# A change to a kernel

A Trainium2 kernel in Tile. Each change is traced through the code before it is run; then its result is given, and at the end why.

## The inputs

From the reference program:

~~~python
D_MODEL = 1024
BATCH = 1
SEQ = 256
DEPTH = 1
HEAD_DIM = 64
ROT_DIM = HEAD_DIM // 4
ROPE_THETA = 500000.0
QBLK = 128
DA_HEADS = 4
DA_V_DIM = 2 * HEAD_DIM
DA_QK_W = DA_HEADS * 2 * HEAD_DIM
DA_V_W = DA_HEADS * DA_V_DIM
DIL_PAIRS = ((128, 1), (512, 4), (2048, 16))
DIL_GROUPS = len(DIL_PAIRS)
DIL_HEADS = 8
DIL_W = DIL_HEADS * HEAD_DIM
IN_COLS = 2 * DA_QK_W + DA_V_W + 3 * DIL_GROUPS * DIL_W + 2 * D_MODEL
N_EXPERTS = 32
TOP_K = 4
D_FF = D_MODEL
SWIGLU_ALPHA = 1.702
SWIGLU_LIMIT = 7.0
MOE_BLK = 128
DN_ALPHA = (2 * DEPTH) ** 0.25
DN_BETA = (8 * DEPTH) ** -0.25
EPS = 1e-5
kernel_name = "hybrid_diffattn_dilated_moe_deepnorm"
_drawn_inputs = setup_inputs
def setup_inputs(seed: int = 0) -> dict:
    key = jax.random.key(seed)
    ks = jax.random.split(key, 24)
    f32 = jnp.float32
    L = DEPTH
    def nrm(k, shape, scale):
        return jax.random.normal(k, shape, f32) * scale
    return {
        "x": nrm(ks[0], (BATCH, SEQ, D_MODEL), 1.0),
        "w_in": nrm(ks[1], (L, D_MODEL, IN_COLS), D_MODEL ** -0.5),
        "b_gate": nrm(ks[2], (L, 2 * D_MODEL), 0.02),
        "lam_q1": nrm(ks[3], (L, HEAD_DIM), 0.1),
        "lam_k1": nrm(ks[4], (L, HEAD_DIM), 0.1),
        "lam_q2": nrm(ks[5], (L, HEAD_DIM), 0.1),
        "lam_k2": nrm(ks[6], (L, HEAD_DIM), 0.1),
        "subln_g": 1.0 + nrm(ks[7], (L, DA_V_DIM), 0.02),
        "w_oa": nrm(ks[8], (L, DA_V_W, D_MODEL), DA_V_W ** -0.5),
        "w_ob": nrm(ks[9], (L, DIL_W, D_MODEL), DIL_W ** -0.5),
        "w_o": nrm(ks[10], (L, D_MODEL, D_MODEL), DN_BETA * D_MODEL ** -0.5),
        "ln1_g": 1.0 + nrm(ks[11], (L, D_MODEL), 0.02),
        "ln1_b": nrm(ks[12], (L, D_MODEL), 0.02),
        "w_router": nrm(ks[13], (L, D_MODEL, N_EXPERTS), D_MODEL ** -0.5),
        "b_router": nrm(ks[14], (L, N_EXPERTS), 0.01),
        "w_gu": nrm(ks[15], (L, N_EXPERTS, D_MODEL, 2 * D_FF), D_MODEL ** -0.5),
        "b_gu": nrm(ks[16], (L, N_EXPERTS, 2 * D_FF), 0.02),
        "w_down": nrm(ks[17], (L, N_EXPERTS, D_FF, D_MODEL), DN_BETA * D_FF ** -0.5),
        "b_down": nrm(ks[18], (L, N_EXPERTS, D_MODEL), 0.02),
        "ln2_g": 1.0 + nrm(ks[19], (L, D_MODEL), 0.02),
        "ln2_b": nrm(ks[20], (L, D_MODEL), 0.02),
    }
def setup_inputs(seed=0):
    import zlib
    import numpy as np
    out = dict(_drawn_inputs(seed))
    spreads = {}
    factors = {'b_gate': 7.744,
     'lam_q1': 4.492,
     'lam_k1': 3.65,
     'lam_q2': 8.0,
     'subln_g': 5.358,
     'b_router': 4.492,
     'b_gu': 8.0,
     'b_down': 6.44,
     'ln2_g': 2.835,
     'ln2_b': 2.949}
    for name, (base, spread) in spreads.items():
        noise = np.random.default_rng([zlib.crc32(name.encode()), seed]).standard_normal(out[name].shape)
        drawn = base * np.exp(spread * noise) if base else spread * noise
        out[name] = __import__('jax').numpy.asarray(drawn.astype(out[name].dtype))
    for name, factor in factors.items():
        out[name] = (out[name] * factor).astype(out[name].dtype)
    return out
~~~

## The kernel

This version passes the check below. Parts that the changes do not touch are left out, as marked.

~~~python
from contextlib import ExitStack
import concourse.bass as bass
import concourse.tile as tile
from concourse import mybir
from concourse._compat import with_exitstack
F32 = mybir.dt.float32
F32R = mybir.dt.float32r
BF = mybir.dt.bfloat16
I32 = mybir.dt.int32
U32 = mybir.dt.uint32
AF = mybir.ActivationFunctionType
OP = mybir.AluOpType
AX = mybir.AxisListType
PSUM = bass.MemoryType.PSUM
T = 256
D = 1024
NE = 32
ALPHA = 2.0 ** 0.25
EPS = 1e-5
LAMBDA_INIT = 0.2
NEG = -1e30
BLOCKS = {2: (64, 64), 3: (64, 64)}
BLOCKS.update({_r: (64,) for _r in (0, 1, *range(4, 18))})
BLOCKS.update({_r: (32,) for _r in range(18, NE)})
_by = {"d": [2, 3], "l": list(range(4, 18)), "s": list(range(18, NE))}
SCHED = [(r, BLOCKS[r]) for r in [0, 1] + [_by[x].pop(0) for x in "sssdsssdssllsllsllslllslllslls"]]
NST = 2
SEQUENCE = [(j, c) for j in (0, 1) for c in (0, 1)] + [(0, 4), (0, 5), (1, 2), (1, 3), (1, 4), (1, 5)]
SEQUENCE[2:2] = [(0, 2), (0, 3)]
for _j in range(2, NE):
    _out = [(_j - 1, 4), (_j - 1, 5)] if _j > 2 else []
    _end = [(_j, 2), (_j, 3)]
    SEQUENCE += [(_j, 0), (_j, 1)] + (_out + _end if _j < NE - 1 else _end + _out)
SEQUENCE += [(NE - 1, 4), (NE - 1, 5)]
RESIDUAL = 10
SLOT = 4112
AHEAD, PITCH = 3, 12
PARTS = (3, 6, 7, 8, 10, 12)
FILLS = [(5, 6, 1), (11, 7, 1), (12, 3, 1), (13, 2, 1), (17, 6, 1), (18, 1, 1), (18, 6, 1)]
DIL = """77 s00; 79 n00 s01; 81 n01; 82 s10; 83 t0; 84 n10 u0 s11; 86 n11 s20; 88 t1 n20 s21; 89 u1; 90 n21 s30;
    92 n30 s31; 94 n31; 98 o0; 99 t2; 100 u2 o1; 101 t3; 102 u3 o2; 103 o3"""
VCS = (("a", 0), ("a", 2), ("a", 4), ("a", 6)), (("a", 0), ("a", 0), ("v", 0), ("v", 0))
POOLS = (82, 85, 88, 91, 94, 95, 97, 99)
C_ID, C_IO = 0, 128
C_KEY, C_POS, C_CAP, C_IOE, C_FOLD = 256, 288, 320, 352, 384
C_KEYC, C_ECOL, C_NH = 416, 417, 418
C_IO32, C_SUM = 419, 547
NCONST = 611
C_TRI, C_CC, C_SS = 0, 128, 160
NFIRST = 192
@with_exitstack
def layer(ctx: ExitStack, tc: tile.TileContext, x_tok, x_t, wmix, b_gate, lam, subln, ln, lnc, w_r, b_r, *rest):
    nc = tc.nc
    EW = rest[0:4] + rest[8:10]
    more, mask0, w_mixed, (b_down, consts, first, masks, out) = rest[4], rest[5], rest[6:8] + rest[10:12], rest[12:]
    def bcast(ap):
        return bass.AP(tensor=ap.tensor, offset=ap.offset, ap=[[0, 128]] + [list(a) for a in ap.ap])
    cp = ctx.enter_context(tc.tile_pool(name="cp", bufs=1, side="left"))
    ringa = ctx.enter_context(tc.tile_pool(name="ringa", bufs=3, side="left"))
    xp = ctx.enter_context(tc.tile_pool(name="xp", bufs=1, side="right"))
    gp = ctx.enter_context(tc.tile_pool(name="gp", bufs=1, side="right"))
    xw = [ringa.tile([128, 4, 768], F32, tag="slot", name="xw") for _ in range(2)]
    for k0, k1 in ((0, 1), (1, 2), (2, 4), (4, 6), (6, 8)):
        nc.sync.dma_start(xw[k0 // 4][:, k0 % 4:k0 % 4 + k1 - k0], x_t[:, k0:k1])
    x1 = xp.tile([128, 2, D], F32)
    def wchunk(i):
        w = ringa.tile([128, SLOT], F32, tag="slot", name="w")
        nc.sync.dma_start(w[:, 0:4096], wmix[i - 1] if i < 16 else w_mixed[i - 16])
        return w
    wch = {1: wchunk(1)}
    cst = cp.tile([128, NCONST], F32)
    nc.sync.dma_start(cst[:, 0:C_IO32], consts)
    nc.sync.dma_start(cst[:, C_IO32:], more)
    ident = cst[:, C_ID:C_ID + 128]
    mhalf = cst[:, C_NH:C_NH + 1]
    lrow = cp.tile([32, 128], F32)
    nc.sync.dma_start(lrow, ln)
    tri = cp.tile([128, 128], BF)
    ones = cp.tile([128, 128], BF)
    man = ctx.enter_context(tc.manual_schedule())
    nc.vector.memset(ones, 1.0)
    mix = ExitStack()
    att = ExitStack()
    mp = mix.enter_context(tc.tile_pool(name="mp", bufs=1, side="right"))
    ws = mix.enter_context(tc.tile_pool(name="ws", bufs=4, side="right"))
    att2 = ExitStack()
    early = ctx.enter_context(tc.tile_pool(name="ringe", bufs=1, side="left"))
    ytile = gp.tile([128, SLOT], F32R, tag="g0", name="ytile")
    g4 = gp.tile([128, SLOT], F32, tag="g1", name="vgates")[:, 0:4096].rearrange("p (i f) -> p i f", i=2)
    ap = att.enter_context(tc.tile_pool(name="ap", bufs=1, side="left"))
    sc = att2.enter_context(tc.tile_pool(name="sc", bufs=2, side="right"))
    ps1s = ExitStack()
    ps1 = ps1s.enter_context(tc.tile_pool(name="ps1", bufs=1, space=PSUM))
    cs1 = ap.tile([128, NFIRST], F32)
    nc.sync.dma_start(cs1, first)
    msk = ap.tile([128, 896], F32)
    nc.sync.dma_start(msk[:, 0:256], mask0)
    nc.sync.dma_start(msk[:, 256:], masks)
    lamt = ap.tile([128, 4, 64], F32, name="lamt")
    slg = ap.tile([128, 128], F32, name="slg")
    nc.sync.dma_start(lamt.rearrange("p a d -> p (a d)"), bcast(lam))
    nc.sync.dma_start(slg, bcast(subln))
    def small(shape, name):
        return ws.tile(shape, F32, name=name, bufs=1)
    wr = small([128, 8, NE], "wr")
    brow = small([128, NE], "brow")
    csr = small([128, NE], "csr")
    wrg = small([128, 8, NE], "wrg")
    lg = small([128, 2, NE], "lg")
    lts = small([128, 128], "lts")
    eq = small([128, 2, 4, NE], "eq")
    bc = mp.tile([128, D], F32, tag="bc", name="bgate")
    def slots8(names, n):
        return [mp.tile([128, 2064], F32R, tag=f"a{i}", name=x)[:, 0:2048].rearrange("p (k t) -> p k t", k=n)
                for i, x in enumerate(names)]
    xh, xl = slots8(("xh", "xl"), 8)
    def split(h, l, src, engine=nc.vector):
        nc.scalar.copy(h, src)
        engine.tensor_tensor(l, src, h.bitcast(F32), op=OP.subtract)
    warm = ps1.tile([128, 128], F32, tag="s", name="warm", bufs=2)
    for i in range(31):
        nc.tensor.matmul(warm, ones, ones, start=i == 0, stop=i == 30)
    lsum = cp.tile([128, 4], F32)
    waiting = []
    def step(f):
        f()
        for d in waiting:
            d[0] -= 1
        due = [d for d in waiting if d[0] <= 0]
        waiting[:] = [d for d in waiting if d[0] > 0]
        for d in due:
            d[1]()
    def later(delay, f):
        waiting.append([delay, f])
    def drain():
        while waiting:
            waiting.pop(0)[1]()
    CH = [0, 1, 2, 3, 4, 6, 7, 9, 10, 5, 8, 11, 12, 16, 13, 14, 15, 17, 18, 19]
    SEQ = []
    for i in CH:
        SEQ += [(i, k, 0) for k in range(8)] if i < 16 else [(i, k, c) for c in range(2) for k in range(4)]
    parts, made = {}, [0]
    def fresh():
        h = ws.tile([128, 512], F32R, tag="wh", name="wh")
        l = ws.tile([128, 512], F32R, tag="wl", name="wl")
        return h, l
    def ahead(n):
        while made[0] < min(n, len(SEQ)):
            i, k, c = SEQ[made[0]]
            made[0] += 1
            if i == 0:
                split(xh[:, k], xl[:, k], xw[k // 4][:, k % 4, 0:T])
            if (i, c) == (19, 0):
                if k == 0:
                    w3.append(gp.tile([128, SLOT], F32R, tag="g1", name="w3"))
                hl = [w3[0][:, (2 * k + u) * 512:(2 * k + u) * 512 + 512] for u in range(2)]
            else:
                hl = fresh()
            if i == 0:
                src = xw[k // 4][:, k % 4, T:]
            elif i < 16:
                src = wch[i][:, k * 512:k * 512 + 512]
            else:
                src = wch[i][:, c * 2048 + k * 512:c * 2048 + k * 512 + 512]
            split(*hl, src, nc.gpsimd if made[0] - 1 in POOLS else nc.vector)
            parts[i, k, c] = hl
    w3 = []
    def tile_of(x, t):
        return x[..., t * 128:t * 128 + 128]
    def turn_of(x, t):
        return x[:, t:T:2]
    def classes(x):
        return x.rearrange("p (t c i) -> p c i t", t=2, c=4)
    def three(o, ah, al, hl, k, t, first, last, of=tile_of):
        h, l = of(ah[:, k], t), of(al[:, k], t)
        n = 0
        for o in o if isinstance(o, tuple) else (o,):
            cs = slice(n, n + o.shape[1])
            n = cs.stop
            nc.tensor.matmul(o, h, hl[0][:, cs], start=first, stop=False)
            nc.tensor.matmul(o, h, hl[1][:, cs], start=False, stop=False)
            nc.tensor.matmul(o, l, hl[0][:, cs], start=False, stop=last)
    def run(i, k, c, acc, ah, al, ka, first, last, of=tile_of):
        p = CH.index(i)
        s_ = SEQ.index((i, k, c)) % 8
        if s_ == (1 if p else 5) and p + 2 < len(CH):
            wch[CH[p + 2]] = wchunk(CH[p + 2])
        ahead(8 * p + s_ + 1 + AHEAD)
        def f():
            for t in range(2):
                three(acc[t], ah, al, parts[i, k, c], ka, t, first, last, of)
        step(f)
        for hook in hooks.get((p, s_), ()):
            hook()
    hooks = {}
    def at(p, s_, f):
        hooks.setdefault((p, s_), []).append(f)
    def proj(i, of=turn_of):
        acc = [ps1.tile([128, 512], F32, tag="acc", name="acc", bufs=4) for _ in range(2)]
        for k in range(8):
            run(i, k, 0, acc, xh, xl, k, k == 0, k == 7, of)
        return acc
    def proj_qk(i):
        acc = proj(i)
        stage[0] += 1
        q = qs[:, stage[0] % 2]
        for t in range(2):
            nc.scalar.copy(q[:, t], acc[t])
        qv = q.rearrange("p t (h e) -> p t h e", e=64)
        qT = ap.tile([128, 4, T], F32, tag="qkT", name="qT", bufs=6)
        def flip(t):
            p = ps1.tile([128, 4, 128], F32, tag="tp", name="tp", bufs=2)
            for c in range(4):
                nc.tensor.transpose(p[:, c], q[:, t, c * 128:c * 128 + 128], ident)
            nc.vector.tensor_copy(qT[:, :, t * 128:t * 128 + 128], p)
        for t in range(2):
            ra = ap.tile([128, 8, 16], F32, tag="ra", name="ra", bufs=2)
            rb = ap.tile([128, 8, 16], F32, tag="rb", name="rb", bufs=2)
            cc = cs1[:, C_CC + 16 * t:C_CC + 16 * t + 16][:, None, :].to_broadcast([128, 8, 16])
            s0 = cs1[:, C_SS + 16 * t:C_SS + 16 * t + 8][:, None, :].to_broadcast([128, 8, 8])
            s1 = cs1[:, C_SS + 16 * t + 8:C_SS + 16 * t + 16][:, None, :].to_broadcast([128, 8, 8])
            nc.gpsimd.tensor_tensor(ra, qv[:, t, :, 0:16], cc, op=OP.mult)
            nc.gpsimd.tensor_tensor(rb[:, :, 0:8], qv[:, t, :, 8:16], s0, op=OP.mult)
            nc.gpsimd.tensor_tensor(rb[:, :, 8:16], qv[:, t, :, 0:8], s1, op=OP.mult)
            nc.gpsimd.tensor_tensor(qv[:, t, :, 0:16], ra, rb, op=OP.add)
            later(3 + 2 * t, lambda t=t: flip(t))
        return qT
    def proj_v(i):
        acc = proj(i)
        v = vs[:, i > 2]
        for t in range(2):
            nc.scalar.copy(v[:, t], acc[t])
        return v
    def proj_vc(i, g):
        acc = proj(i, tile_of)
        for t in range(2):
            for u in range(2):
                eng, delay = VCS[g][2 * t + u]
                def out(t=t, u=u):
                    copy = nc.vector.tensor_copy if eng == "v" else nc.scalar.copy
                    copy(vc[g * 64:g * 64 + 64, 2 * t + u], acc[t][u * 64:u * 64 + 64])
                if delay:
                    later(delay, out)
                else:
                    out()
    def y_tile(i):
        return ytile[:, i * 2048:i * 2048 + 2048].rearrange("p (u k t) -> p u k t", u=2, k=4)
# ... lines 248 to 253 left out
    def lambdas():
        scr = ap.tile([128, 64], F32, tag="ya", name="scr", bufs=2)
        for j in range(2):
            nc.vector.tensor_tensor_reduce(scr, lamt[:, 2 * j], lamt[:, 2 * j + 1], scale=1.0, scalar=0.0,
                                           op0=OP.mult, op1=OP.add, accum_out=lsum[:, j:j + 1])
        nc.scalar.activation(lsum[:, 0:2], lsum[:, 0:2], AF.Exp)
        nc.vector.tensor_scalar(lsum[:, 2:3], lsum[:, 0:1], lsum[:, 1:2], LAMBDA_INIT, op0=OP.subtract, op1=OP.add)
        nc.vector.tensor_scalar(neglam, lsum[:, 2:3], -1.0, None, op0=OP.mult)
        nc.vector.tensor_scalar(slg, slg, 1.0 - LAMBDA_INIT, None, op0=OP.mult)
        nc.vector.tensor_copy(tri, cs1[:, C_TRI:C_TRI + 128])
    def head(h):
        e = sc.tile([128, 2, 384], F32, tag="e", name="e", bufs=2)
        st = sc.tile([128, 16], F32, tag="st", name="st")
        of, MASK = (slice(0, 128), slice(128, 384)), (msk[:, 256:384], msk[:, 0:256])
        def scores():
            s = [ps1.tile([128, 384], F32, tag="s", name="s", bufs=2) for _ in range(2)]
# ... lines 270 to 283 left out
        def difference():
            nc.vector.reciprocal(st[:, 12:16], st[:, 8:12])
            nc.vector.tensor_scalar(st[:, 14:16], st[:, 14:16], neglam, None, op0=OP.mult)
            for t in range(2):
                nc.vector.tensor_scalar(e[:, 1, of[t]], e[:, 1, of[t]], st[:, 14 + t:15 + t], None, op0=OP.mult)
                nc.vector.scalar_tensor_tensor(e[:, 0, of[t]], e[:, 0, of[t]], st[:, 12 + t:13 + t], e[:, 1, of[t]],
                                               op0=OP.mult, op1=OP.add)
        aT = sc.tile([128, 3, 128], F32, tag="pT", name="aT", bufs=2)
        yn = ap.tile([128, 2, 128], F32, tag="ya", name="yn", bufs=2)
        sq = sc.tile([128, 8], F32, tag="sq", name="sq")
        o = []
        def flip():
            p = ps1.tile([128, 3, 128], F32, tag="tp", name="tp", bufs=2)
            for k in range(3):
                nc.tensor.transpose(p[:, k], e[:, 0, k * 128:k * 128 + 128], ident)
            nc.scalar.copy(aT, p)
        def values():
            o.append(ps1.tile([128, 2, 128], F32, tag="s", name="o", bufs=2))
            for t in range(2):
                for k in range(1 + t):
                    nc.tensor.matmul(o[0][:, t], aT[:, t + k], va[:, k, h * 128:h * 128 + 128], start=k == 0, stop=k == t)
            for t in range(2):
                nc.scalar.activation(yn[:, t], o[0][:, t], AF.Square, accum_out=sq[:, t:t + 1])
        def norm():
            nc.vector.tensor_scalar(sq[:, 2:4], sq[:, 0:2], 1.0 / 128, EPS, op0=OP.mult, op1=OP.add)
            nc.gpsimd.tensor_tensor(sq[:, 4:6], sq[:, 2:4], mhalf.to_broadcast([128, 2]), op=OP.pow)
        def scaled():
            for t in range(2):
                nc.vector.scalar_tensor_tensor(yn[:, t], o[0][:, t], sq[:, 4 + t:5 + t], slg, op0=OP.mult, op1=OP.mult)
        def back():
            p = ps1.tile([128, 2, 128], F32, tag="tp", name="tp", bufs=2)
            for t in range(2):
                nc.tensor.transpose(p[:, t], yn[:, t], ident)
            split(ya[:, 0, h], ya[:, 1, h], p.rearrange("p a b -> p (a b)"))
# ... lines 318 to 321 left out
    SLOTS = ["e", "b", "b", "c", A, G0, A, A, "d", G1]
    NS = len(SLOTS)
    ITEMS = list(SEQUENCE)
    NORM = next(i for i in range(6 * (NE - 4), len(ITEMS)) if i % NS == SLOTS.index(G0))
    ITEMS.insert(NORM, "norm")
    chunks, src = {}, {}
    def slot(i, n):
        if i >= NORM + NS:
            i = NORM + 1 + (i - NORM - NS) % (NS - 1)
        s_ = SLOTS[i % NS]
        pool, tag = (rings[s_], "slot") if isinstance(s_, str) else s_
        return pool.tile([128, SLOT], F32, tag=tag, name="w")[:, 0:n]
    def sources(j, idx):
        if j < NST:
            return [e[j] for e in EW]
        e = bass.ds(nc.sync.value_load(idx, min_val=0, max_val=NE - 1), 1)
        return [w[e].rearrange("o p f -> (o p) f") for w in EW]
    filled, rings, ring = [0], {"e": early}, ExitStack()
    def pool(name, bufs, side, st=ring):
        return st.enter_context(tc.tile_pool(name=name, bufs=bufs, side=side, reuse_waits="tile"))
    def scores_done():
        att.close()
        rings["b"] = pool("ringb", 2, "left")
# ... lines 345 to 365 left out
        at(p, s_, lambda n=n: [fill() for _ in range(n)])
# ... lines 367 to 370 left out
    OFE = (slice(0, 256), slice(256, 640))
    def dilated_s(c, t):
        if t == 0:
            dil[c] = (sc.tile([128, 2, 640], F32, tag="e", name="ed", bufs=2),
                      sc.tile([128, 16], F32, tag="std", name="std", bufs=3))
        e, st = dil[c]
        n = 128 + 128 * t
        ss = [ps1.tile([128, n + 128], F32, tag="s", name="s", bufs=2) for _ in range(2)]
# ... lines 379 to 394 left out
    def dilated_n(c, t):
        e, st = dil[c]
        nc.vector.reciprocal(st[:, 12 + 2 * t:14 + 2 * t], st[:, 8 + 2 * t:10 + 2 * t])
        for j in range(2):
            nc.vector.tensor_scalar(e[:, j, OFE[t]], e[:, j, OFE[t]], st[:, 12 + 2 * t + j:13 + 2 * t + j], None,
                                    op0=OP.mult)
    def flips(c, js, ks):
        p = ps1.tile([128, len(js), len(ks), 128], F32, tag="tp", name="tp", bufs=2)
        for i, j in enumerate(js):
            for u, k in enumerate(ks):
                nc.tensor.transpose(p[:, i, u], dil[c][0][:, j, k * 128:k * 128 + 128], ident)
        to = dil[c, "T"][:, js[0]:js[-1] + 1, ks[0]:ks[-1] + 1]
        if js == (1,):
            nc.vector.tensor_copy(to, p)
        else:
            nc.scalar.copy(to, p)
    def dilated_t(c):
        dil[c, "T"] = sc.tile([128, 2, 5, 128], F32, tag="pT", name="eT", bufs=2)
        flips(c, (0, 1), (0, 1))
        flips(c, (0,), (2, 3, 4))
    def dilated_u(c):
        flips(c, (1,), (2, 3, 4))
    def dilated_o(c):
# ... lines 418 to 420 left out
        o = ps1.tile([128, 2, 128], F32, tag="s", name="o", bufs=2)
# ... lines 422 to 432 left out
    lncol = cp.tile([128, 2, 8], F32, name="lncol")
    def inputs():
        nc.sync.dma_start(bc, bcast(b_gate[0:D]))
        nc.sync.dma_start(x1, x_tok)
        nc.sync.dma_start(wr, w_r)
        nc.sync.dma_start(lncol, lnc)
        nc.sync.dma_start(brow, bcast(b_r))
    def router_sums():
        nc.gpsimd.tensor_tensor(wrg, wr, lncol[:, 0][:, :, None].to_broadcast([128, 8, NE]), op=OP.mult)
        p = ps1.tile([2, NE], F32, tag="s", name="gb", bufs=2)
# ... lines 443 to 446 left out
        def rows():
            p = ps1.tile([128, 2, NE], F32, tag="s", name="bw", bufs=2)
            for i in range(2):
                nc.tensor.matmul(p[:, i], ident[0:2, i:i + 1].to_broadcast([2, 128]), gb, start=True, stop=True)
            nc.vector.tensor_scalar(csr, p[:, 0], -1.0, None, op0=OP.mult)
            nc.vector.tensor_tensor(brow, brow, p[:, 1], op=OP.add)
# ... lines 453 to 457 left out
    at(8, 2, router_sums)
    for one in DIL.split(";"):
        i, *what = one.split()
        at(int(i) // 8, int(i) % 8, lambda what=what: [dilated[w[0]](*[int(a) for a in w[1:]]) for w in what])
# ... lines 462 to 466 left out
    def proj_gate(g, bc):
        acc = proj(12 + g)
        if not g:
            gates.extend(g4[:, i].rearrange("p (c n) -> p c n", c=4) for i in range(2))
        for t in range(2):
            to = acc[t] if g == 1 else gates[t][:, g]
            nc.vector.tensor_tensor(to, acc[t], bc[:, (g % 2) * 512:(g % 2) * 512 + 512], op=OP.add)
            nc.scalar.activation(to, to, AF.Tanh, scale=0.5)
        if g == 1:
            for t in range(2):
                y = gates[t][:, 1]
                nc.vector.scalar_tensor_tensor(y, acc[t], 1.0, y, op0=OP.add, op1=OP.mult)
    def accs():
        a = [[ps1.tile([128, 512], F32, tag="acc", name="acc", bufs=4) for _ in range(2)] for _ in range(2)]
        return [[a[c][t] for c in range(2)] for t in range(2)]
    m = [x.rearrange("p (u k) t -> p u k t", u=2) for x in slots8(("m0", "m1"), 8)]
    def gated(b, c, acc):
# ... lines 484 to 486 left out
        def flip(t):
            p = ps1.tile([128, 4, 128], F32, tag="tp", name="tp", bufs=2)
            for k in range(4):
                nc.tensor.transpose(p[:, k], gates[t][:, 2 + c, k * 128:k * 128 + 128], ident)
            ts = slice(t * 128, t * 128 + 128)
            h = m[c][:, 0, :, ts]
            nc.scalar.activation(h, p, AF.Copy, scale=0.5)
            nc.vector.scalar_tensor_tensor(m[c][:, 1, :, ts], p, 0.5, h.bitcast(F32), op0=OP.mult, op1=OP.subtract)
# ... lines 495 to 499 left out
    def gated_product(b, yy):
        acc = accs()
        for c in range(2):
            for k in range(4):
                run(16 + b, k, c, [acc[t][c] for t in range(2)], yy[:, 0], yy[:, 1], k, k == 0, k == 3)
            if (b, c) != (0, 1):
                gated(b, c, acc)
            else:
                nc.scalar.copy(gates[0][:, 1], acc[0][1])
                nc.vector.tensor_copy(gates[1][:, 1], acc[1][1])
# ... lines 510 to 513 left out
    wk0 = pool("wk0", 1, "left")
    bc2 = wk0.tile([128, D], F32, tag="xg0", name="bgate")
# ... lines 516 to 522 left out
    acc[1][1] = acc[1][1][:, 0:256], ps1.tile([128, 256], F32, tag="s", name="acc", bufs=2)
# ... lines 524 to 526 left out
    top = cp.tile([128, 2, 8], F32)
    tix = cp.tile([128, 2, 8], U32)
    mkb = cp.tile([128, 2, NE], BF)
    io32 = cst[:, C_IOE:C_IOE + NE]
    rg = cp.tile([128, 4, NE], F32)
    zT0 = mp.tile([128, 2, 4, 128], F32, tag="bc", name="zT0")
    oh0 = wk0.tile([128, 2, 64 * NST], F32, tag="oh", name="oh0")
    mvs = [(cp.tile([128, 2 + t, 6], F32, name=f"bns{t}"),
            cp.tile([128, 5], F32, tag="mv", name="mv", bufs=2)) for t in range(2)]
    def normed(t, c0, c1, o):
        zs = x1[:, t, c0:c1]
        nc.vector.scalar_tensor_tensor(zs, zs, ALPHA, o, op0=OP.mult, op1=OP.add)
        nc.vector.bn_stats(mvs[t][0][:, (c0 + 256) // 512 if c0 < 768 else 2], x1[:, t, c0:c1])
    def norm_end(stt, mv):
        nc.vector.bn_aggr(mv[:, 0:2], stt)
        nc.vector.tensor_scalar(mv[:, 2:3], mv[:, 1:2], EPS, None, op0=OP.add)
        nc.gpsimd.tensor_tensor(mv[:, 3:4], mv[:, 2:3], mhalf, op=OP.pow)
    def norm_shift(mv):
        nc.vector.scalar_tensor_tensor(mv[:, 4:5], mv[:, 0:1], -1.0, mv[:, 3:4], op0=OP.mult, op1=OP.mult)
    def norm_rows(t):
        mv = mvs[t][1]
        for c in range(2):
            z = x1[:, t, c * 512:c * 512 + 512]
            nc.scalar.activation(z, z, AF.Identity, bias=mv[:, 4:5], scale=mv[:, 3:4])
    def flip_rows(t, k0, n, zT):
        p = ps1.tile([128, n, 128], F32, tag="tp", name="tp", bufs=2)
        for k in range(n):
            nc.tensor.transpose(p[:, k], x1[:, t, (k0 + k) * 128:(k0 + k) * 128 + 128], ident)
        nc.scalar.copy(zT, p)
        return zT
    lp = ps1.tile([128, 4, NE], F32, tag="s", name="lp", bufs=2)
    def into(i, l, r, start=False):
        nc.tensor.matmul(lp[:, i], l, r, start=start, stop=True, skip_group_check=True)
    def logits(lt, zT, k0):
        for k in range(zT.shape[1]):
            o = lt[32 * k:32 * k + 32, :]
            nc.tensor.matmul(o, wrg[:, k0 + k], zT[:, k], start=k0 == 0, stop=k0 > 0, skip_group_check=True)
    def logits_end(t, zT=None, k0=8):
        into(t, lts, cst[:, C_FOLD:C_FOLD + NE], t == 0)
        for k in range(k0, 8):
            into(t, zT[:, k], wrg[:, k])
    def top4(t):
        mv = mvs[t][1]
        nc.vector.scalar_tensor_tensor(lg[:, t], csr, mv[:, 0:1], lp[:, t], op0=OP.mult, op1=OP.add)
        nc.vector.scalar_tensor_tensor(lg[:, t], lg[:, t], mv[:, 3:4], brow, op0=OP.mult, op1=OP.add)
        nc.vector.max(top[:, t], lg[:, t])
        nc.vector.max_index(tix[:, t], top[:, t], lg[:, t])
        nc.vector.tensor_tensor(eq[:, t], io32[:, None, :].to_broadcast([128, 4, NE]),
                                tix[:, t, 0:4][:, :, None].to_broadcast([128, 4, NE]), op=OP.is_equal)
        with nc.allow_low_precision("zeros and ones"):
            nc.vector.tensor_reduce(mkb[:, t], eq[:, t].rearrange("p j e -> p e j"), axis=AX.X, op=OP.add)
    def ranks(t):
        if t:
            into(3, ones, mkb[:, 0])
        into(2 + t, tri, mkb[:, t])
    def places(t):
        nc.vector.scalar_tensor_tensor(rg[:, t], lp[:, 2 + t], 1.0, mkb[:, t], op0=OP.add, op1=OP.mult)
        nc.vector.tensor_tensor(oh0[:, t].rearrange("p (j i) -> p j i", j=NST),
                                cst[:, C_IO:C_IO + 64][:, None, :].to_broadcast([128, NST, 64]),
                                rg[:, t, 0:NST][:, :, None].to_broadcast([128, NST, 64]), op=OP.is_equal)
    def first_rows(t, ks):
        for k in ks:
            nc.tensor.matmul(xg0p[k % 4][:, k // 4], x1[:, t, k * 128:k * 128 + 128], oh0[:, t],
                             start=t == 0 and k < 4, stop=t == 1, skip_group_check=True)
    def first_out(k):
        g, b = lncol[:, 0, k:k + 1], lncol[:, 1, k:k + 1]
        if k % 2:
            nc.scalar.activation(xg0[:, k], xg0p[k % 4][:, k // 4], AF.Identity, bias=b, scale=g)
        else:
            nc.vector.tensor_scalar(xg0[:, k], xg0p[k % 4][:, k // 4], g, b, op0=OP.mult, op1=OP.add)
    assert not waiting
    ahead(len(SEQ))
    def w_o(t, c, ks, h=None):
        for k in ks:
            hl = parts[19, k, c]
            o = acc[t][c]
            if h is not None:
                o, hl = o[h], [x[:, h * 256:h * 256 + 256] for x in hl]
            three(o, m[1][:, 0], m[1][:, 1], hl, k, t, False, k == 3)
    zT1 = wk0.tile([128, 8, 128], F32, tag="xg0", name="zT1")
# ... lines 607 to 616 left out
    lt = ps1.tile([128, 128], F32, tag="acc", name="lt", bufs=4)
# ... lines 618 to 629 left out
    lt = ps1.tile([128, 128], F32, tag="acc", name="lt", bufs=4)
# ... lines 631 to 642 left out
    xg0p = [ps1.tile([128, 2, 128], F32, tag="acc", name="xgp0", bufs=4) for _ in range(4)]
# ... lines 644 to 651 left out
    xg0 = wk0.tile([128, 8, 64 * NST], F32, tag="xg0", name="xg0")
# ... lines 653 to 655 left out
    def second_rows(k):
        first_rows(1, [k])
        first_out(k)
# ... lines 659 to 662 left out
    def spread(which, i):
        p = ps1.tile([128, 512], F32, tag="tp", name="lnp", bufs=2)
        for q in range(4):
            r = 16 * which + 4 * i + q
            nc.tensor.matmul(p[:, q * 128:q * 128 + 128], ident[0:32, r:r + 1].to_broadcast([32, 128]), lrow,
                             start=True, stop=True)
        return p
    def norm_spread():
        w = chunks["norm"]
        for i in range(4):
            later(3 + 3 * i, lambda i=i: nc.scalar.copy(w[:, i * 512:i * 512 + 512], spread(1, i)))
    def onehot(rank, oh):
        for t in range(2):
            nc.vector.tensor_scalar(oh[:, t], cst[:, C_IO:C_IO + oh.shape[2]], rank[t], None, op0=OP.is_equal)
    def weighted(rank, gate, n=64):
        og = wk.tile([128, 2, 128], F32, tag="og", name="og")
# ... lines 679 to 681 left out
        ogT = wk.tile([128, 2, 128], F32, tag="ogT", name="ogT", bufs=3)
        def flip():
            p = ps1.tile([128, 2, 128], F32, tag="tp", name="ogp", bufs=2)
            for t in range(2):
                nc.tensor.transpose(p[:, t], og[:, t], ident)
            nc.scalar.copy(ogT, p)
# ... lines 688 to 690 left out
    def gather(oh, n):
        xgs.append(xgs.pop(0))
        xg = xgs[-1][0].tile([128, 8, 128], F32, tag=xgs[-1][1], name="xg")
        def half(k):
            p = ps1.tile([128, 4, 128], F32, tag="tp", name="xgp", bufs=2)
# ... lines 696 to 712 left out
    def bias_of(w):
        bias = cp.tile([128, 16], F32, tag="bgu", name="bgu", bufs=3)
        nc.gpsimd.tensor_copy(bias, w[:, 4096:SLOT])
        return bias
    def expert_in(ws_, xg, at_, w, n, done, between=None):
        g = ps1.tile([128, 512], F32, tag="s", name="gu", bufs=2)
        m = 64 // w
        def some(k):
            for i in range(2 * m):
                e, u = divmod(i, 2)
                o = ((k + e) % 4 * 2 + u) * 512
                nc.tensor.matmul(g[i * w:i * w + w, :], xg[:, k + e, at_:at_ + w], ws_(2 * n + k // 4)[:, o:o + 512],
                                 start=k == 0, stop=k + m == 8)
# ... lines 726 to 732 left out
    def expert_in_end(bias, g, n, w, act, delay):
        bias = bias.rearrange("p (c n u) -> p c n u", n=2, u=2)[:, :, n]
        gt = wk.tile([128, 512], F32, tag="gt", name="gt", bufs=3)
        nc.scalar.copy(gt, g)
        def flip():
            p = ps1.tile([128, 4, 2, w], F32, tag="tp", name="gup", bufs=2)
# ... lines 739 to 744 left out
            h = wk.tile([128, 4, 2, w], F32, tag="h", name="h")
# ... lines 746 to 753 left out
    def back(d, ogT, cs, ended=None, delay=2):
        dn = wk.tile([128, 512], F32, tag="gt", name="ds_", bufs=3)
        nc.scalar.copy(dn[:, cs], d)
        def add():
            for t in range(2):
                for n in range(2):
                    rs = slice(n * 64, n * 64 + 64)
                    add_to_y(ogT[rs, t], dn[rs, cs], t, n, cs)
                if ended:
                    ended(t, cs)
        later(delay, add)
    def expert_out(ws_, act, ogT, w, done, last=False):
        m = 64 // w
        def some(d, k, cs):
            q = slice(cs.start // 256, cs.stop // 256)
            for i in range(2 * m):
                n, e = divmod(i, m)
                of = ws_(4 + (k + e) // 4).rearrange("p (q k n c) -> p k n q c", q=2, k=4, n=2)
                nc.tensor.matmul(d[i * w:i * w + w, :].rearrange("p (q c) -> p q c", c=256), act[:, k + e],
                                 of[:, (k + e) % 4, n, q], start=k == 0, stop=k + m == 8, skip_group_check=True)
        for cs in [slice(0, 256), slice(256, 512)] if last else [slice(0, 512)]:
            d = ps1.tile([128, cs.stop - cs.start], F32, tag="s", name="dn", bufs=2)
            for k in range(0, 8, m):
                step(lambda: some(d, k, cs))
                if done and cs.stop == 512 and (k + m) % 4 == 0:
                    done(4 + k // 4)
            back(d, ogT, cs, last_norm if last else None, 0 if cs.start else 2)
    y = [[ps1.tile([128, 512], F32, tag="acc", name="y", bufs=4) for _ in range(2)] for _ in range(2)]
    touched = set()
    def add_to_y(lhs, rhs, t, n, cs=slice(0, 512)):
        nc.tensor.matmul(y[t][n][:, cs], lhs, rhs, start=(t, n) not in touched, stop=False, skip_group_check=True)
        touched.add((t, n))
    def cols(a, k, j):
        return [a[:, k + t, j:j + 1] for t in range(2)]
    def rank(j, b):
        if b == 0:
            return cols(rgs, 0, j)
        r = cp.tile([128, 2], F32, tag="rk", name="rk", bufs=4)
        nc.vector.tensor_scalar(r, rgs[:, 0:2, j], 64.0 * b, None, op0=OP.subtract)
        return [r[:, t:t + 1] for t in range(2)]
    key = cp.tile([128, NE], F32)
    col = cp.tile([NE, 4], F32)
    cmp = cp.tile([NE, NE], F32)
    perm = cp.tile([NE, NE], F32)
    oc = cp.tile([128, 2, NE], F32)
    order = cp.tile([128, NE], I32)
    gw = cp.tile([128, 2, 4], F32)
    gs = cp.tile([128, 8], F32)
    rgT = cp.tile([NE, 4, 128], F32)
    rgs = cp.tile([128, 4, NE], F32)
    cap = cst[:, C_CAP:C_CAP + NE]
    cums = cp.tile([128, 2, 1 + NE], F32)
    cum = cums[:, 1]
    nov = cp.tile([128, 1], I32)
    cnt = cp.tile([128, 1], F32)
    def sort_a():
        p = ps1.tile([128, 2, NE], F32, tag="tp", name="cn", bufs=2)
        nc.tensor.matmul(p[:, 0], ones, mkb[:, 0], start=True, stop=False)
        nc.tensor.matmul(p[:, 0], ones, mkb[:, 1], start=False, stop=True)
        nc.tensor.matmul(p[0:NE, 1, 0:1], mkb[:, 0], ones[:, 0:1], start=True, stop=False)
        nc.tensor.matmul(p[0:NE, 1, 0:1], mkb[:, 1], ones[:, 0:1], start=False, stop=True)
        nc.vector.scalar_tensor_tensor(key, p[:, 0], 32.0, cst[:, C_KEY:C_KEY + NE], op0=OP.mult, op1=OP.add)
        nc.vector.tensor_copy(col[:, 3:4], p[0:NE, 1, 0:1])
        nc.vector.tensor_scalar(col[:, 0:1], col[:, 3:4], 32.0, cst[0:NE, C_KEYC:C_KEYC + 1], op0=OP.mult, op1=OP.add)
        nc.vector.tensor_scalar(cmp, key[0:NE], col[:, 0:1], None, op0=OP.is_gt)
        nc.vector.tensor_reduce(col[:, 1:2], cmp, axis=AX.X, op=OP.add)
        nc.vector.tensor_scalar(perm, cst[0:NE, C_POS:C_POS + NE], col[:, 1:2], None, op0=OP.is_equal)
    def sort_b():
        p = ps1.tile([128, 2, NE], F32, tag="tp", name="po", bufs=2)
        nc.tensor.matmul(p[:, 0], cst[0:NE, C_ECOL:C_ECOL + 1].to_broadcast([NE, 128]), perm, start=True, stop=True)
        nc.tensor.matmul(p[:, 1], col[:, 3:4].to_broadcast([NE, 128]), perm, start=True, stop=True)
        nc.vector.tensor_copy(oc, p)
        nc.vector.tensor_copy(order, oc[:, 0])
    def gates_of_four():
        nc.vector.tensor_scalar(gs[:, 0:2], top[:, :, 0], -1.0, None, op0=OP.mult)
        for t in range(2):
            nc.scalar.activation(gw[:, t], top[:, t, 0:4], AF.Exp, bias=gs[:, t:t + 1], accum_out=gs[:, 2 + t:3 + t])
        nc.vector.reciprocal(gs[:, 4:6], gs[:, 2:4])
        for t in range(2):
            nc.vector.tensor_scalar(gw[:, t], gw[:, t], gs[:, 4 + t:5 + t], None, op0=OP.mult)
            nc.vector.tensor_tensor(eq[:, t], eq[:, t], gw[:, t][:, :, None].to_broadcast([128, 4, NE]), op=OP.mult)
            nc.vector.tensor_reduce(rg[:, 2 + t], eq[:, t].rearrange("p j e -> p e j"), axis=AX.X, op=OP.add)
    def sort_c():
        p = ps1.tile([NE, 4, 128], F32, tag="tp", name="prt", bufs=2)
        for j in range(4):
            nc.tensor.transpose(p[:, j], rg[:, j], ident)
        nc.vector.tensor_copy(rgT, p)
    def sort_d():
        p = ps1.tile([128, 4, NE], F32, tag="tp", name="prs", bufs=2)
        for j in range(4):
            nc.tensor.matmul(p[:, j], rgT[:, j], perm, start=True, stop=True)
        nc.vector.tensor_copy(rgs, p)
    def scale_rows():
        def part(c, i):
            rows_done.append((c, i))
            p = spread(0, 2 * i + c)
            for t in range(2):
                z = x1[:, t, c * 512:c * 512 + 512]
                nc.vector.tensor_tensor(z, z, p, op=(OP.mult, OP.add)[i])
        for c in range(2):
            for i in range(2):
                later(4 + 4 * c + 2 * i, lambda c=c, i=i: part(c, i))
    def overflow():
        ov = wk.tile([128, 4, NE], F32, tag="h", name="ov")
        nc.gpsimd.tensor_tensor(ov[:, 0], oc[:, 1], cap, op=OP.subtract)
        nc.gpsimd.tensor_scalar(ov[:, 1], ov[:, 0], 0.0, None, op0=OP.is_gt)
        for m in range(1, 4):
            nc.gpsimd.tensor_scalar(ov[:, 2], ov[:, 0], 64.0 * m, None, op0=OP.is_gt)
            nc.gpsimd.tensor_tensor(ov[:, 1], ov[:, 1], ov[:, 2], op=OP.add)
        nc.gpsimd.memset(cums, 0.0)
        nc.gpsimd.tensor_copy(cums[:, 0, 1:], ov[:, 1])
        for m in range(5):
            s = 1 << m
            a, b = cums[:, m % 2], cums[:, (m + 1) % 2]
            nc.gpsimd.tensor_copy(b[:, 1:1 + s], a[:, 1:1 + s])
            nc.gpsimd.tensor_tensor(b[:, 1 + s:], a[:, 1 + s:], a[:, 1:1 + NE - s], op=OP.add)
        nc.gpsimd.tensor_copy(nov, cum[:, NE:NE + 1])
        nc.gpsimd.memset(cnt, 0.0)
    while filled[0] < NS:
        fill()
    later(3, sort_a)
    later(1, gates_of_four)
    later(6, sort_b)
    later(7, sort_c)
    later(8, sort_d)
    later(8, overflow)
    blocks = [(j, b) for j, (_, ns) in enumerate(SCHED) for b in range(len(ns))]
    place = {(j, 0): (xg0, 64 * j) for j in range(NST)}
    def prepare(j):
        for b in range(len(SCHED[j][1])):
            if (j, b) not in place:
                oh = wk0.tile([128, 2, 128], F32, tag="oh", name="oh")
                n, found = 0, {}
                for jb in blocks[blocks.index((j, b)):]:
                    w = SCHED[jb[0]][1][jb[1]]
                    if n + w > 128:
                        break
                    onehot(rank(*jb), oh[:, :, n:n + w])
                    found[jb] = n
                    n += w
                xg = gather(oh, n)
                place.update({jb: (xg, k) for jb, k in found.items()})
    def residual(n):
        bdn = wk.tile([NE, 512], F32, tag="gt", name="bdn", bufs=3)
        nc.scalar.dma_start(bdn, b_down[:, n * 512:n * 512 + 512])
        aid = wk0.tile([128, 128], F32, tag="oh", name="aid")
        nc.vector.tensor_scalar(aid, ident, ALPHA, None, op0=OP.mult)
        for t in range(2):
            later(2 + t, lambda t=t: add_to_y(aid, x1[:, t, n * 512:n * 512 + 512], t, n))
        for t in range(2):
            later(6 + t, lambda t=t: add_to_y(rgT[:, 2 + t], bdn, t, n))
    stt = [cp.tile([128, 4, 6], F32, tag="bns2", name="bns2", bufs=2) for _ in range(2)]
    mv = [cp.tile([128, 5], F32, tag="mv", name="mv", bufs=2) for _ in range(2)]
    def last_norm(t, cs):
        q = cs.start // 256
        for n in range(2):
            nc.vector.bn_stats(stt[t][:, 2 * n + q], y[t][n][:, cs])
        if q == 1:
            norm_end(stt[t], mv[t])
            if t == 0:
                nc.gpsimd.tensor_scalar(mv[0][:, 4:5], mv[0][:, 0:1], mv[0][:, 3:4], -1.0, op0=OP.mult, op1=OP.mult)
    order_left = [x for x in ITEMS if x != "norm"]
    consumed = set()
    def done(j, c):
        consumed.add((j, c))
        while order_left and order_left[0] in consumed:
            order_left.pop(0)
            fill()
    acts, ogTs, biases = {}, {}, {}
    def way_in(j, n):
        ns = SCHED[j][1]
        if n == 0:
            biases[j] = bias_of(chunks[j, 0])
            acts[j] = [wk.tile([128, 8, w], F32, tag="act", name="act", bufs=3) for w in ns]
        for b, w in enumerate(ns):
            g = expert_in(lambda c: chunks[j, c], *place[j, b], w, n, (lambda c: done(j, c)) if b == len(ns) - 1 else None,
                          second_rows if j + n == 0 else None)
            expert_in_end(biases[j], g, n, w, acts[j][b], 2)
    def way_out(j):
        ns = SCHED[j][1]
        for b, w in enumerate(ns):
            expert_out(lambda c: chunks[j, c], acts[j][b], ogTs[j][b], w,
                       (lambda c: done(j, c)) if b == len(ns) - 1 else None, j == NE - 1)
    for j, (_, ns) in enumerate(SCHED):
        if RESIDUAL <= j < RESIDUAL + 2:
            residual(j - RESIDUAL)
        if j == NE - 3:
            norm_spread()
        if j + 1 < NE:
            prepare(j + 1)
        if j == RESIDUAL - 1:
            scale_rows()
        way_in(j, 0)
        if j == NE - 1:
            way_in(j, 1)
        if j:
            way_out(j - 1)
        ogTs[j] = [weighted(rank(j, b), cols(rgs, 2, j), w) for b, w in enumerate(ns)]
        if j < NE - 1:
            way_in(j, 1)
    drain()
    lnt = chunks["norm"]
    n_over = nc.values_load(nov[0:1, 0:1], min_val=0, max_val=48)
    with tc.If(n_over > 0):
        with tc.For_i(0, n_over, 1):
            sel = wk.tile([128, 3, NE], F32, tag="og", name="sel")
            val = cp.tile([128, 8], F32, tag="val", name="val")
            ei = cp.tile([128, 1], I32, tag="ei", name="ei")
            nc.vector.tensor_scalar(sel[:, 0], cum[:, 1:], cnt, None, op0=OP.is_gt)
            nc.vector.tensor_scalar(sel[:, 1], cum[:, 0:NE], cnt, None, op0=OP.is_le)
            nc.vector.tensor_tensor(sel[:, 0], sel[:, 0], sel[:, 1], op=OP.mult)
            nc.vector.tensor_scalar(sel[:, 1], cum[:, 0:NE], cnt, -64.0, op0=OP.subtract, op1=OP.mult)
            nc.vector.tensor_tensor(sel[:, 1], sel[:, 1], cap, op=OP.add)
            for i, row in enumerate([oc[:, 0], sel[:, 1], rgs[:, 0], rgs[:, 1], rgs[:, 2], rgs[:, 3]]):
                nc.vector.tensor_tensor_reduce(sel[:, 2], sel[:, 0], row, scale=1.0, scalar=0.0, op0=OP.mult,
                                               op1=OP.add, accum_out=val[:, i:i + 1])
            nc.vector.tensor_copy(ei, val[:, 0:1])
            for t in range(2):
                nc.vector.tensor_scalar(val[:, 2 + t:3 + t], val[:, 2 + t:3 + t], val[:, 1:2], None, op0=OP.subtract)
            sr = sources(NE, ei[0:1, 0:1])
            w12 = []
            for c in range(6):
                w12.append(slot(len(ITEMS) + c, 4096 if c else SLOT))
                nc.sync.dma_start(w12[c], sr[c])
            oh = wk0.tile([128, 2, 128], F32, tag="oh", name="oh")
            rk = [val[:, 2 + t:3 + t] for t in range(2)]
            onehot(rk, oh[:, :, 0:64])
            ogT = weighted(rk, [val[:, 4 + t:5 + t] for t in range(2)])
            xg = gather(oh, 64)
            drain()
            act = wk.tile([128, 8, 64], F32, tag="act", name="act", bufs=3)
            bias = bias_of(w12[0])
            for n in range(2):
                expert_in_end(bias, expert_in(w12.__getitem__, xg, 0, 64, n, None), n, 64, act, 1)
            expert_out(w12.__getitem__, act, ogT, 64, None)
            drain()
            nc.vector.tensor_scalar(cnt, cnt, 1.0, None, op0=OP.add)
    way_out(NE - 1)
    drain()
    def out_piece(t, c0, c1):
        nc.sync.dma_start(out[t, :, c0:c1], x1[:, t, c0:c1])
    h, g, b = x1[:, 0, 0:512], lnt[:, 0:512], lnt[:, D:D + 512]
    nc.scalar.activation(h, y[0][0], AF.Identity, bias=mv[0][:, 4:5], scale=mv[0][:, 3:4])
    nc.gpsimd.tensor_tensor(h, h, g, op=OP.mult)
    nc.gpsimd.tensor_tensor(h, h, b, op=OP.add)
    for t, c in ((0, 1), (1, 0), (1, 1)):
        h = x1[:, t, c * 512:c * 512 + 512]
        nc.vector.scalar_tensor_tensor(h, y[t][c], mv[t][:, 0:1], lnt[:, c * 512:c * 512 + 512], op0=OP.subtract,
                                       op1=OP.mult)
        for u in range(1 + t * c):
            n = 512 >> t * c
            c0 = c * 512 + u * n
            h = x1[:, t, c0:c0 + n]
            nc.vector.scalar_tensor_tensor(h, h, mv[t][:, 3:4], lnt[:, D + c0:D + c0 + n], op0=OP.mult, op1=OP.add)
            out_piece(t, c0, c0 + n)
        if (t, c) == (1, 0):
            out_piece(0, 0, 512)
    ex.close()
    ps1s.close()
    ring.close()
def _layout(inputs):
    import numpy as np
    tok = np.arange(T)
    order = np.argsort(tok // 128 * 128 + tok % 4 * 32 + tok % 128 // 4)
    x = inputs["x"][0][order]
    a = {"x_tok": x.reshape(2, 128, D).transpose(1, 0, 2), "x_t": x.reshape(2, 128, 8, 128).transpose(3, 2, 1, 0).reshape(128, 8, T)}
    w_in = inputs["w_in"][0].reshape(8, 128, 16, 512).transpose(2, 1, 0, 3).reshape(16, 128, 4096)
    a["x_t"] = np.concatenate([a["x_t"], w_in[0].reshape(128, 8, 512)], axis=2)
    a["wmix"] = w_in[1:]
    def half(w):
        return w.reshape(4, 128, 2, 512).transpose(1, 2, 0, 3).reshape(128, 4096)
    w_o = inputs["w_o"][0]
    a["wg6"], a["wg7"] = half(inputs["w_oa"][0]), half(inputs["w_ob"][0])
    a["wd2"], a["wd3"] = half(w_o[:512]), half(w_o[512:])
    a["b_gate"] = inputs["b_gate"][0]
    a["lam"] = np.concatenate([inputs[n][0] for n in ("lam_q1", "lam_k1", "lam_q2", "lam_k2")])
    a["subln"] = inputs["subln_g"][0]
    a["ln"] = np.stack([np.concatenate([inputs[f"ln{i}_g"][0], inputs[f"ln{i}_b"][0]]) for i in (1, 2)])
    a["ln"] = a["ln"].reshape(32, 128)
    a["lnc"] = np.stack([inputs["ln1_g"][0].reshape(8, 128).T, inputs["ln1_b"][0].reshape(8, 128).T], axis=1)
    a["w_r"] = inputs["w_router"][0].reshape(8, 128, NE).transpose(1, 0, 2)
    a["b_r"] = inputs["b_router"][0]
    gu = inputs["w_gu"][0].reshape(NE, 2, 4, 128, 2, 2, 512).transpose(0, 5, 1, 3, 2, 4, 6).reshape(NE, 4, 128, 4096)
    bias = inputs["b_gu"][0].reshape(NE, 2, 2, 4, 128).transpose(0, 4, 3, 2, 1).reshape(NE, 128, 16)
    a["wg0"] = np.concatenate([gu[:, 0], bias], axis=2)
    for c in range(1, 4):
        a[f"wg{c}"] = gu[:, c]
    dn = inputs["w_down"][0].reshape(NE, 2, 4, 128, 2, 2, 256).transpose(1, 0, 3, 5, 2, 4, 6).reshape(2, NE, 128, 4096)
    for c in range(2):
        a[f"wd{c}"] = dn[c]
    a["b_down"] = inputs["b_down"][0]
    c = np.zeros((128, NCONST), np.float32)
    f = np.zeros((128, NFIRST), np.float32)
    p = np.arange(128)
    c[:, C_ID:C_ID + 128] = np.eye(128)
    c[:, C_IO:C_IO + 128] = p % 64 + 1
    c[:, C_IO32:C_IO32 + 128] = p % 32 + 1
    c[:, C_SUM:C_SUM + 64] = p[:, None] % 64 == p[None, :64]
    f[:, C_TRI:C_TRI + 128] = p[:, None] < p[None, :]
    c[:, C_IOE:C_IOE + NE] = p[:NE]
    freq = np.float32(500000.0) ** (-np.arange(0, 16, 2, dtype=np.float32) / np.float32(16))
    ang = order.astype(np.float32)[:, None] * freq.astype(np.float32)[None, :]
    cos, sin = np.cos(ang).reshape(2, 128, 8), np.sin(ang).reshape(2, 128, 8)
    for t in range(2):
        f[:, C_CC + 16 * t:C_CC + 16 * t + 16] = np.concatenate([cos[t], cos[t]], axis=1)
        f[:, C_SS + 16 * t:C_SS + 16 * t + 16] = np.concatenate([-sin[t], sin[t]], axis=1)
    e = np.arange(NE)
    key = (31 - e) + np.where(e < NST, 65536.0 * (NST - e), 0.0)
    c[:, C_KEY:C_KEY + NE] = key
    c[:NE, C_KEYC] = key
    c[:NE, C_ECOL] = e
    c[:, C_POS:C_POS + NE] = [r for r, _ in SCHED]
    c[:, C_NH] = -0.5
    c[:, C_FOLD:C_FOLD + NE] = p[:, None] % NE == p[None, :NE]
    c[:, C_CAP:C_CAP + NE] = [sum(n) for _, n in SCHED]
    a["consts"], a["wg4"], a["first"] = c[:, 0:C_IO32], c[:, C_IO32:], f
    m = np.full((128, 896), NEG, np.float32)
    q = order.reshape(2, 128, 1)
    k = order.reshape(1, T)
    of_class = np.stack([order.reshape(2, 4, 32)[:, c].T.reshape(64) for c in np.arange(128) // 32])
    m[:, 0:256][k <= q[1]] = 0.0
    for t, n, c in ((0, 128, 256), (1, 256, 512)):
        m[:, c:c + n][(k <= q[t])[:, :n] & (q[t] - k <= 128)[:, :n]] = 0.0
        for g, dilation in ((0, 4), (1, 16)):
            m[:, c + n + 64 * g:c + n + 64 * g + 64][(of_class <= q[t]) & ((q[t] - of_class) % dilation == 0)] = 0.0
    a["wg5"], a["masks"] = m[:, 0:256], m[:, 256:]
    return a, order
_ARGS = ["x_tok", "x_t", "wmix", "b_gate", "lam", "subln", "ln", "lnc", "w_r", "b_r"] + [
    f"wg{c}" for c in range(8)] + [f"wd{c}" for c in range(4)] + ["b_down", "consts", "first", "masks"]
def kernel(**inputs):
    import numpy as np
    import concourse.bacc as bacc
    from concourse.bass_utils import run_bass_kernel_spmd
    laid, order = _layout({k: np.asarray(v) for k, v in inputs.items()})
    nc = bacc.Bacc("TRN2", target_bir_lowering=False, num_devices=1)
    arrays, args = {}, []
    for name in _ARGS:
        a = np.ascontiguousarray(laid[name])
        arrays[f"in_{name}_dram"] = a
        args.append(nc.dram_tensor(f"in_{name}_dram", a.shape, mybir.dt.from_np(a.dtype), kind="ExternalInput").ap())
    args.append(nc.dram_tensor("out_0_dram", (2, 128, D), F32, kind="ExternalOutput").ap())
    with tile.TileContext(nc) as tc:
        layer(tc, *args)
    r = run_bass_kernel_spmd(nc, [arrays], core_ids=[0])
    got = np.asarray(r.results[0]["out_0_dram"]).reshape(T, D)
    res = np.empty_like(got)
    res[order] = got
    return res.reshape(1, T, D)
~~~

## The check

Each version is built for the chip and then run in the instruction-level simulator with its race detector on. The run must end, and the outputs must be finite and agree with the reference within bounds. A version can fail by a data race, a semaphore race, a deadlock, NaN or inf, wrong values, a read of memory that it has not written, or a refusal by the build. The simulator fills memory that was never written with NaN and refuses most reads of bytes that still belong to an earlier tile. Tile gives a tile its slot at its first write; tiles of one tag take their slots in the order in which the code first writes them, while other ready work may be reordered; a deadlock over slots is found when the kernel is built.

## Change 1, to the kernel above

~~~diff
--- before.py
+++ after.py
@@ -23,7 +23,7 @@
 BLOCKS.update({_r: (64,) for _r in (0, 1, *range(4, 18))})
 BLOCKS.update({_r: (32,) for _r in range(18, NE)})
 _by = {"d": [2, 3], "l": list(range(4, 18)), "s": list(range(18, NE))}
-SCHED = [(r, BLOCKS[r]) for r in [0, 1] + [_by[x].pop(0) for x in "sssdsssdssllsllsllslllslllslls"]]
+SCHED = [(r, BLOCKS[r]) for r in [0, 1] + [_by[x].pop(0) for x in "ssdssdllsllsllsllsllsllsllssss"]]
 NST = 2
 SEQUENCE = [(j, c) for j in (0, 1) for c in (0, 1)] + [(0, 4), (0, 5), (1, 2), (1, 3), (1, 4), (1, 5)]
 SEQUENCE[2:2] = [(0, 2), (0, 3)]
@@ -32,13 +32,13 @@
     _end = [(_j, 2), (_j, 3)]
     SEQUENCE += [(_j, 0), (_j, 1)] + (_out + _end if _j < NE - 1 else _end + _out)
 SEQUENCE += [(NE - 1, 4), (NE - 1, 5)]
-RESIDUAL = 10
+RESIDUAL = (10, 12)
 SLOT = 4112
 AHEAD, PITCH = 3, 12
 PARTS = (3, 6, 7, 8, 10, 12)
 FILLS = [(5, 6, 1), (11, 7, 1), (12, 3, 1), (13, 2, 1), (17, 6, 1), (18, 1, 1), (18, 6, 1)]
-DIL = """77 s00; 79 n00 s01; 81 n01; 82 s10; 83 t0; 84 n10 u0 s11; 86 n11 s20; 88 t1 n20 s21; 89 u1; 90 n21 s30;
-    92 n30 s31; 94 n31; 98 o0; 99 t2; 100 u2 o1; 101 t3; 102 u3 o2; 103 o3"""
+DIL = """77 s00; 79 n00 s01; 81 n01; 82 s10; 83 t0; 84 n10 s11; 85 u0; 86 n11 s20; 88 t1 n20 s21; 89 u1; 90 n21;
+    91 s30; 92 n30; 93 s31; 95 n31; 98 o0; 99 t2; 100 u2 o1; 101 t3; 102 u3 o2; 103 o3"""
 VCS = (("a", 0), ("a", 2), ("a", 4), ("a", 6)), (("a", 0), ("a", 0), ("v", 0), ("v", 0))
 POOLS = (82, 85, 88, 91, 94, 95, 97, 99)
 C_ID, C_IO = 0, 128
@@ -60,7 +60,7 @@
     xp = ctx.enter_context(tc.tile_pool(name="xp", bufs=1, side="right"))
     gp = ctx.enter_context(tc.tile_pool(name="gp", bufs=1, side="right"))
     xw = [ringa.tile([128, 4, 768], F32, tag="slot", name="xw") for _ in range(2)]
-    for k0, k1 in ((0, 1), (1, 2), (2, 4), (4, 6), (6, 8)):
+    for k0, k1 in ((0, 1), (1, 2), (2, 3), (3, 4), (4, 6), (6, 8)):
         nc.sync.dma_start(xw[k0 // 4][:, k0 % 4:k0 % 4 + k1 - k0], x_t[:, k0:k1])
     x1 = xp.tile([128, 2, D], F32)
     def wchunk(i):
@@ -935,13 +935,13 @@
             expert_out(lambda c: chunks[j, c], acts[j][b], ogTs[j][b], w,
                        (lambda c: done(j, c)) if b == len(ns) - 1 else None, j == NE - 1)
     for j, (_, ns) in enumerate(SCHED):
-        if RESIDUAL <= j < RESIDUAL + 2:
-            residual(j - RESIDUAL)
+        if j in RESIDUAL:
+            residual(RESIDUAL.index(j))
         if j == NE - 3:
             norm_spread()
         if j + 1 < NE:
             prepare(j + 1)
-        if j == RESIDUAL - 1:
+        if j == RESIDUAL[0] - 1:
             scale_rows()
         way_in(j, 0)
         if j == NE - 1:
~~~

### Trace

1. The diff, in order.
 - `SCHED`: a new order of block kinds for j = 2..31. It touches `place`, `cap`, `perm`, and the order of tags `xg`, `oh`, `act`, `ogT`, `gt`.
 - `RESIDUAL`: 10 and 11 become the tuple (10, 12). Touches `aid` (tag `oh`) and `bdn` (tag `gt`).
 - `DIL`: u0 84→85, s30 90→91, s31 92→93, n31 94→95. Touches `e`, `std`, `pT`, PSUM tags `s` and `tp`.
 - `x_t` load: (2,4) becomes (2,3), (3,4).
 - Loop: `j in RESIDUAL`, `RESIDUAL.index(j)`, `RESIDUAL[0] - 1`.

2. Does `"ssdssdllsllsllsllsllsllsllssss"` fit the lists? "ssdssd" gives 4 s and 2 d. "lls" seven times gives 14 l and 7 s, and "sss" adds 3 s. That is 14 s, 14 l, 2 d: 30 pops, no list exhausted. The doubles land at j = 4 and 7, and j = 28..31 are s. `C_POS` takes r from `SCHED` and `C_CAP` takes `sum(n)`, so rank and capacity move together; the overflow total is unchanged. No index breaks.

3. Packing in `prepare`, limit 128.
 - Old: {2,3,4}=96, {5a,5b}=128, {6,7,8}=96, {9a,9b}=128, {10,11,12}=128.
 - New: {2,3,4a}=128, {4b,5,6}=128, {7a,7b}=128, {8,9}=128, {10,11}=96, {12,13}=96, {14,15}=128, and finally {26,27}=128, {28,29,30,31}=128.
 - Widths 96 and 128 both occurred before, and every group fits `oh` of 128 columns. Offsets are free-dimension offsets in `xg[:, k + e, at_:at_ + w]`.

4. A double now straddles two groups: can 4a's tile be reused too early? The length of `xgs` is not printed. It is at least two, since the old {5a,5b} gather at j=4 precedes the last reads of {2,3,4}. With exactly two, {4b,5,6} is gathered at j=3 over the tile of experts 0 and 1, last read at j=1. {7a,7b} is gathered at j=6 over the tile last read at j=4. {8,9} at j=7 replaces the one last read at j=6. {10,11} at j=9 replaces j=7's. At the end, {28..31} at j=27 replaces {24,25}. No gather is ahead of a read it must wait for.

5. Is a gather finished before its first use? `half` in `gather` is left out, but its stage delays count steps. The s steps are `range(0, 8, m)` with m=2 in `expert_out`; taking `expert_in` alike, a run of s after s has 4+4+4=12 steps. The old j=4 gathered for j=5 in such a run. The new shortest gathering iterations are j=3 and j=6, also s after s, 12 steps each. Others have 20 or more, so the old minimum is not undercut.

6. `scale_rows` still runs at j=9, after `prepare(10)`. Both versions gather a group in that same call, so the relative delays against `rows_done` match. The j=9 iteration is l after l: 8+8+8=24 steps, beyond the longest delay, 4+4+2=10. The residual at j=10 therefore reads finished rows.

7. `aid` shares tag `oh`, one buffer, with `prepare`. Could an `oh` write sit between an `aid` write and its later reads? At j=10, `prepare(11)` finds 11 in place; at j=12, `prepare(13)` finds 13 in place. Neither allocates `oh`. `prepare(12)` at j=11 does, long after the `aid` reads at steps 2 and 3 of j=10. Had the second residual stayed at 11, `aid` would have met that gather; the tuple keeps them apart.

8. `bdn`, tag `gt`, three buffers. At j=10 the order of first writes in the tag is gt(9,0), dn(8), gt(9,1), bdn, gt(10,0), dn(9), gt(10,1). The last comes after 4+8+4=16 steps; `bdn` is read at steps 6 and 7. At j=12 the next turn comes after 8+8+8=24 steps. No cyclic wait.

9. `act` and `ogT`, three buffers each. Allocation runs 3, 4a, 4b, 5, 6, 7a, 7b, 8. Slot mates: 4b with 2, 5 with 3, 7a with 4b, 7b with 5, 8 with 6. `way_out(2)` runs at j=3, `way_out(3)` at j=4, `way_out(5)` at j=6, `way_out(6)` at j=7: each occupant is consumed first. At j=31 the parked act(31) and one loop act occupy different slots.

10. `norm_spread` at j=29 needs `chunks["norm"]`. NORM is the first i ≥ 168 with i%10=5, so 175. Consumed before j=29: 29·4+28·2=172, so at least 182 items are filled. Item 165, the slot's previous occupant, is consumed. j=29 now has 12 steps and the last copy is due at step 12; a leftover would be carried or drained before `lnt` is used.

11. `DIL`, buffers. u0 at 85 still precedes s20 at 86, which takes expert-free slot two of `e` from dil[0]. s30 at 91 takes dil[1]'s slot after t1 (88) and u1 (89). "Expert-free" is a slip: it is simply dil[0]'s slot. n30 at 92 follows s30, n31 at 95 follows s31, and t3 waits until 101. `pT`: t2 at 99 after o0 at 98, t3 at 101 after o1 at 100. Each flip consumes its `tp` tile in the same call.

12. Two questions remain on s30 and s31. The gap s30→n30 shrinks from 2 positions to 1, so an internal `later` of 2 in `dilated_s` would let `reciprocal` read unwritten sums; a delay of 1 would not, since `step` runs due work before the hooks. And `scores_done` closes the pool of `msk`; a trigger fixed at position 92 would precede s31 at 93. `dilated_s` is partly left out and the trigger is not printed. What is printed, `FILLS` (11,7)=95 as the first ring fill after `e`, still follows 93. Neither hazard is shown.

13. The load split: k0=2 writes `xw[0][:, 2:3]`, k0=3 writes `xw[0][:, 3:4]`, from matching source columns. Same bytes, disjoint. The Trainium skill leaves two DMAs unordered, which is harmless here because they overlap nowhere; Tile makes the readers wait.

14. No printed line yields a failure. The riskiest new access is 4a and 4b in separate `xg` tiles, closed by `if (j, b) not in place` delaying the next gather to j=6. The remaining doubt is the unprinted body of `dilated_s` and the trigger of `scores_done`. The forecast is a pass.

Verdict before the run: it passes the check (chance of passing: 85 in 100).

### Result

The version passed the check. It also gave the right result on a Trainium2 chip.

## Why change 1 passed

A near version deadlocked:

~~~text
DeadlockException: Deadlock detected!
Tile oh_4657 (needed by I-4658, InstTensorScalarPtr from kernel.py::676) is waiting for a slot of tag 'oh' (without tag= or offset=, a tile's tag is its name) of pool 'wk0' (bufs=1); all of that tag's slots are held by aid_4655.
Tile w_4709 (needed by I-4710, InstDMACopy from kernel.py::363) is waiting for a slot of tag 'slot' of pool 'ringa' (bufs=3); all of that tag's slots are held by w_4479, w_4514, w_4524.
If the tiles on a line above must be live at the same time, raise bufs= for their tag or give some of them another tag.
  line 1095, in kernel: with tile.TileContext(nc) as tc:
~~~

From that version to this one (the hunks that bear on the fault; one other is left out):

~~~diff
--- before.py
+++ after.py
@@ -33,11 +33,11 @@
     SEQUENCE += [(_j, 0), (_j, 1)] + (_out + _end if _j < NE - 1 else _end + _out)
 SEQUENCE += [(NE - 1, 4), (NE - 1, 5)]
-RESIDUAL = 10
+RESIDUAL = (10, 12)
 SLOT = 4112
 AHEAD, PITCH = 3, 12
 PARTS = (3, 6, 7, 8, 10, 12)
 FILLS = [(5, 6, 1), (11, 7, 1), (12, 3, 1), (13, 2, 1), (17, 6, 1), (18, 1, 1), (18, 6, 1)]
-DIL = """77 s00; 79 n00 s01; 81 n01; 82 s10; 83 t0; 84 n10 u0 s11; 86 n11 s20; 88 t1 n20 s21; 89 u1; 90 n21 s30;
-    92 n30 s31; 94 n31; 98 o0; 99 t2; 100 u2 o1; 101 t3; 102 u3 o2; 103 o3"""
+DIL = """77 s00; 79 n00 s01; 81 n01; 82 s10; 83 t0; 84 n10 s11; 85 u0; 86 n11 s20; 88 t1 n20 s21; 89 u1; 90 n21;
+    91 s30; 92 n30; 93 s31; 95 n31; 98 o0; 99 t2; 100 u2 o1; 101 t3; 102 u3 o2; 103 o3"""
 VCS = (("a", 0), ("a", 2), ("a", 4), ("a", 6)), (("a", 0), ("a", 0), ("v", 0), ("v", 0))
 POOLS = (82, 85, 88, 91, 94, 95, 97, 99)
@@ -936,11 +936,11 @@
                        (lambda c: done(j, c)) if b == len(ns) - 1 else None, j == NE - 1)
     for j, (_, ns) in enumerate(SCHED):
-        if RESIDUAL <= j < RESIDUAL + 2:
-            residual(j - RESIDUAL)
+        if j in RESIDUAL:
+            residual(RESIDUAL.index(j))
         if j == NE - 3:
             norm_spread()
         if j + 1 < NE:
             prepare(j + 1)
-        if j == RESIDUAL - 1:
+        if j == RESIDUAL[0] - 1:
             scale_rows()
         way_in(j, 0)
~~~

In the near version `residual` ran at j = 10 and 11. Each call writes `aid` into tag `oh` of `wk0`, whose `bufs=1`, and defers the matmuls that read it with `later(2 + t, ...)`. In the same iteration `prepare(j + 1)` follows.

The new `SCHED` packs {10,11} and {12,13}, so at j = 11 `prepare(12)` finds 12 unplaced and writes a new `oh` through `onehot` before those deferred matmuls are even issued. The message names this: `oh_4657` waits for a slot "held by aid_4655". The iteration is not named, so j = 11 is likely. Likely too, later work on the blocked engine is what those matmuls or their predecessors need, which closes the cycle. The `w_4709` line is likely a consequence.

The rule comes from the message and the code: a single-slot tag must not be asked for again before the holder's last reader when that reader or its predecessors need the new write or later work on the blocked engine.

`RESIDUAL = (10, 12)` with `if j in RESIDUAL` holds it. At j = 10 and 12, experts 11 and 13 are already in `place`, so `if (j, b) not in place` is false and no `oh` is requested there. The original order packed {10,11,12}, which protected both j = 10 and j = 11.

The DIL moves and the split load do not touch this tag.

The trace in hindsight. Step 7 decided it: it found the `aid` and `oh` collision at j = 11 and the tuple that avoids it.

Step 5 is false where it says "Others have 20 or more". Iterations 13, 19 and 25 also gather, each a narrow expert after a wide one, giving 4+8+4 = 16 steps on the step's own counting. The minimum stays 12, so its conclusion stands.

Steps 4, 5, 10, 11 and 12 rest partly on left-out lines: the length of `xgs`, the steps of `expert_in`, `fill`, `dilated_o`, and `dilated_s` with the `scores_done` trigger.

The pass settles, for the checked run, the doubts about s30 to n30 and the closing of `msk`; the chip result was right as well.

To carry over. When a schedule change moves the iterations that allocate from a `bufs=1` tag, list every other tile of that tag whose reads are deferred, and check that no new allocation falls between its write and those reads, or that those reads and their predecessors need neither the new write nor later work on the engine it blocks.
